# A change to a kernel

A Trainium2 kernel in Tile. Each change is traced through the code before it is run; then its result is given, and at the end why.

## The inputs

From the reference program:

~~~python
D_MODEL = 1024
BATCH = 1
SEQ = 1024
DEPTH = 2
DEC_BATCH = 8
DEC_SEQ = 1
PAST_LEN = 8192
PAGE_SIZE = 128
N_A_LAYERS = DEPTH // 2
N_B_LAYERS = DEPTH - N_A_LAYERS
A_HEADS = 8
A_DK = D_MODEL // A_HEADS
A_DV = D_MODEL // A_HEADS
A_CHUNK = 64
B_HEAD_DIM = 64
B_HEADS = D_MODEL // B_HEAD_DIM
B_KV_HEADS = 4
B_GROUP = B_HEADS // B_KV_HEADS
WINDOW = 128
BLOCK = 128
ATTN_SCALE = 1.0 / math.sqrt(B_HEAD_DIM)
N_BUCKETS = 32
MAX_DISTANCE = 128
D_FF = 4 * D_MODEL
EPS = 1e-6
NEG = -1e30
kernel_name = 'yoco_hgrn2_swa_sink_decoder'
_drawn_inputs = setup_inputs
def setup_inputs(seed: int = 0) -> dict:
    key = jax.random.key(seed)
    ks = jax.random.split(key, 24)
    f32 = jnp.float32
    d = D_MODEL
    w_buf = min(WINDOW, PAST_LEN)
    def nrm(k, shape, scale):
        return jax.random.normal(k, shape, f32) * scale
    a_in_cols = 2 * A_HEADS * A_DK + 2 * A_HEADS * A_DV
    return {
        'x_prompt': nrm(ks[0], (BATCH, SEQ, d), 1.0),
        'x_sample': nrm(ks[1], (DEC_BATCH, DEC_SEQ, d), 1.0),
        'state_hgrn': nrm(ks[2], (N_A_LAYERS, DEC_BATCH, A_HEADS, A_DK, A_DV), 0.3),
        'cache_k_win': nrm(ks[3], (DEC_BATCH, w_buf, B_KV_HEADS, B_HEAD_DIM), 1.0),
        'cache_v_win': nrm(ks[4], (DEC_BATCH, w_buf, B_KV_HEADS, B_HEAD_DIM), 1.0),
        'w_a_in': nrm(ks[5], (N_A_LAYERS, d, a_in_cols), d ** -0.5),
        'a_lb': nrm(ks[6], (N_A_LAYERS + 1, A_HEADS * A_DK), 0.5),
        'a_gnorm': 1.0 + nrm(ks[7], (N_A_LAYERS, A_DV), 0.02),
        'w_a_out': nrm(ks[8], (N_A_LAYERS, A_HEADS * A_DV, d), (A_HEADS * A_DV) ** -0.5),
        'g_mix': 1.0 + nrm(ks[9], (DEPTH, d), 0.02),
        'g_mlp': 1.0 + nrm(ks[10], (DEPTH, d), 0.02),
        'g_kv': 1.0 + nrm(ks[11], (d,), 0.02),
        'w_kv': nrm(ks[12], (d, 2 * B_KV_HEADS * B_HEAD_DIM), d ** -0.5),
        'w_b_q': nrm(ks[13], (N_B_LAYERS, d, B_HEADS * B_HEAD_DIM), d ** -0.5),
        'b_sink': nrm(ks[14], (N_B_LAYERS, B_HEADS), 0.5),
        'w_b_out': nrm(ks[15], (N_B_LAYERS, B_HEADS * B_HEAD_DIM, d), (B_HEADS * B_HEAD_DIM) ** -0.5),
        'rel_bias': nrm(ks[16], (N_BUCKETS, B_HEADS), 0.5),
        'w_up': nrm(ks[17], (DEPTH, d, D_FF), d ** -0.5),
        'w_down': nrm(ks[18], (DEPTH, D_FF, d), D_FF ** -0.5),
        'g_final': 1.0 + nrm(ks[19], (d,), 0.02),
    }
def setup_inputs(seed=0):
    import zlib
    import numpy as np
    out = dict(_drawn_inputs(seed))
    spreads = {}
    factors = {'a_gnorm': 4.24, 'g_kv': 22.423, 'b_sink': 8.0, 'g_final': 23.147, 'g_mlp': 3.61}
    for name, (base, spread) in spreads.items():
        noise = np.random.default_rng([zlib.crc32(name.encode()), seed]).standard_normal(out[name].shape)
        drawn = base * np.exp(spread * noise) if base else spread * noise
        out[name] = jnp.asarray(drawn.astype(out[name].dtype))
    for name, factor in factors.items():
        out[name] = (out[name] * factor).astype(out[name].dtype)
    return out
~~~

## The kernel

This version passes the check below. Parts that the changes do not touch are left out, as marked.

~~~python
from contextlib import ExitStack
import concourse.bass as bass
import concourse.tile as tile
from concourse import mybir
from concourse._compat import with_exitstack
from concourse.masks import make_identity
F32 = mybir.dt.float32
F32R = mybir.dt.float32r
U32 = mybir.dt.uint32
AF = mybir.ActivationFunctionType
ALU = mybir.AluOpType
PSUM = bass.MemoryType.PSUM
DRAM = bass.MemoryType.DRAM
P = 128
D = 1024
SEQ = 1024
NS = 8
T = SEQ + NS
NK = D // P
NCH = 3
CH = T // NCH
H = 8
HB = 16
KV = 4
DFF = 4096
FG = 4
# ... lines 27 to 32 stand in the diff
@with_exitstack
def trunk(ctx: ExitStack, tc: tile.TileContext, x_prompt, x_sample, state_hgrn, cache_k, cache_v,
          w_a_in, a_lb, a_gnorm, w_a_out, g_mix, g_mlp, g_kv, w_kv, w_b_q, b_sink, w_b_out,
          rel_bias, w_up, w_down, g_final, picks,
          y_prompt, y_sample, st_prompt, st_sample, kc_prompt, vc_prompt, kc_sample, vc_sample):
    nc = tc.nc
    V, S, G, PE, SY = nc.vector, nc.scalar, nc.gpsimd, nc.tensor, nc.sync
    cp = ctx.enter_context(tc.tile_pool(name="const", bufs=1))
    ap = ctx.enter_context(tc.tile_pool(name="act", bufs=NA))
    wp = ctx.enter_context(tc.tile_pool(name="wts", bufs=2))
    pp = ctx.enter_context(tc.tile_pool(name="psum", bufs=8, space=PSUM))
    dp = ctx.enter_context(tc.tile_pool(name="dram", bufs=1, space=DRAM))
    n_tile = [0]
    def uid(name):
        n_tile[0] += 1
        return f"{name}_{n_tile[0]}"
    def A(dt=F32, name="a"):
        return ap.tile([P, T], dt, tag="a", name=uid(name))
    def ps():
        return pp.tile([P, 512], F32, tag="ps", name=uid("ps"))
    CS = [slice(c * CH, (c + 1) * CH) for c in range(NCH)]
    FC = [slice(0, 384), slice(384, 768), slice(768, T)]
    HALF = (slice(0, 512), slice(512, 1024))
    def f32(t):
        return t.bitcast(F32)
    def blk(i):
        return slice(i * P, (i + 1) * P)
    setup = A(F32, "setup")
    rows, rel = setup[:57, :P], setup[:33, P:P + HB + 2 * P + 1]
    rbn = setup[:33, 480:480 + P].rearrange("p (i b h) -> p i b h", i=2, h=HB // 2)
    for r0, src in ((0, g_mix), (16, g_mlp), (32, a_lb)):
        S.dma_start(out=rows[r0:r0 + 16], in_=src.rearrange("l (k p) -> (l k) p", p=P))
    S.dma_start(out=rows[48:56], in_=g_kv.rearrange("(k p) -> k p", p=P))
    S.dma_start(out=rows[56:57], in_=a_gnorm)
    S.dma_start(out=rel[:32, :HB], in_=rel_bias)
    S.dma_start(out=rel[32:33, :HB], in_=b_sink)
    S.dma_start(out=rel[:, HB:], in_=picks)
    xin = {}
    def load_x(i):
        xin[i] = t = A(F32, "xin")
        if i < NBLK:
            SY.dma_start(out=t[:, :D], in_=x_prompt[0, blk(i), :])
        else:
            SY.dma_start(out=t[:NS, :D], in_=x_sample[:, 0, :])
# ... lines 77 to 82 left out
    V.memset(ones_d, 1.0 / D)
    eps_t = cp.tile([P, 1], F32, name="eps_t")
    V.memset(eps_t, EPS)
    o = ps()
    PE.transpose(out=o[:, :57], in_=rows, identity=ident[:57, :57])
    cols = cp.tile([P, 57], F32, name="cols")
    V.tensor_copy(out=cols, in_=o[:, :57])
    gm0, gm1, gl0, gl1, a0, a1, gkv = (cols[:, i * NK:(i + 1) * NK] for i in range(7))
# ... lines 91 to 94 left out
    for i in range(2):
        V.tensor_scalar(out=rbn[:, i], in0=rel[:, i * HG:(i + 1) * HG].unsqueeze(1).broadcast_to([33, NS, HG]),
                        scalar1=-1.0, scalar2=None, op0=ALU.mult)
    V.tensor_scalar(out=rel[:, :HB], in0=rel[:, :HB], scalar1=-1.0, scalar2=None, op0=ALU.mult)
    o = ps()
    for i in range(2):
        PE.matmul(o[:64, i * (P + 1):(i + 1) * (P + 1)], lhsT=rbn[:, i].rearrange("p b h -> p (b h)"),
                  rhs=rel[:, HB:HB + P + 1], start=True, stop=True)
    PE.matmul(o[:, 2 * P + 2:2 * P + 2 + HB], lhsT=rel[:, HB + P + 1:], rhs=rel[:, :HB], start=True, stop=True)
    bias_s = cp.tile([64, 2, P + 1], F32, name="bias_s")
    V.tensor_copy(out=bias_s, in_=o[:64, :2 * P + 2].rearrange("p (i c) -> p i c", i=2))
    nsk = cp.tile([P, HB], F32, name="nsk")
    V.tensor_copy(out=nsk, in_=o[:, 2 * P + 2:2 * P + 2 + HB])
    vrow = cp.tile([HB, 384], F32, name="vrow")
    V.memset(vrow, BIG)
    o = ps()
    PE.matmul(o[:HB, :P], lhsT=rel[:, :HB], rhs=rel[:, HB:HB + P], start=True, stop=True)
    V.tensor_copy(out=vrow[:, P:2 * P], in_=o[:HB, :P])
    scr = dp.tile([HB, P * 384], F32, name="scr")
    scr_t = scr[:, :P * 383].rearrange("h (r c) -> r h c", c=383)
    def toeplitz(g):
# ... lines 116 to 143 stand in the diff
        for i in (1, 0, 2):
            w_in_spec(i * D + h * P)
        if 1 <= h < H - 1:
            w_in_spec(3 * D + (h - 1) * P)
    w_in_spec(3 * D + (H - 2) * P)
# ... lines 149 to 159 stand in the diff
    b_order = ["k0", "v0", 0, 1, 2, 3, "k1", "v1", 4, 5, 6, 7]
    for e in b_order:
        if isinstance(e, str):
            specs.append(dict(src=w_kv, k0=0, nk=NK, c0=(0 if e[0] == "k" else 2 * P) + int(e[1]) * P, ncols=P, g=gkv))
        else:
            specs.append(dict(src=w_b_q[0], k0=0, nk=NK, c0=e * P, ncols=P, g=gm1))
    for k0 in (0, NK // 2):
        for m in range(NK // 2):
            specs.append(dict(src=w_b_out[0], k0=k0, nk=NK // 2, c0=m * 2 * P, ncols=2 * P))
    mlp_specs(1)
    taken, R = [0], None
    def want_raw(n):
        while len(raws) < min(n, len(specs)):
            raws.append(load_raw(**specs[len(raws)]))
# ... lines 174 to 190 stand in the diff
        for step in side[j:]:
            step()
    def job(xs, evac, w=None, col=0, cuts=CS, late=None):
        st = {}
        def step(k, i):
# ... lines 196 to 206 stand in the diff
                    evac(st["o"])
                else:
                    late.append(lambda: evac(st["o"]))
        n = len(xs)
        return [lambda k=k, i=i: step(k, i) for k in range(n) for i in range(3)]
    def split(t):
        h = A(F32R, "h")
        S.activation(out=h, in_=t, func=AF.Copy)
        l = A(F32R, "l")
        V.tensor_tensor(out=l, in0=t, in1=f32(h), op=ALU.subtract)
        return h, l
    def newton(dst, s_ps, r0, tmp):
        V.tensor_tensor(out=tmp, in0=r0, in1=r0, op=ALU.mult)
        V.scalar_tensor_tensor(out=tmp, in0=s_ps, scalar=EPS, in1=tmp, op0=ALU.add, op1=ALU.mult)
        V.tensor_scalar(out=tmp, in0=tmp, scalar1=-0.5, scalar2=1.5, op0=ALU.mult, op1=ALU.add)
        V.tensor_tensor(out=dst, in0=r0, in1=tmp, op=ALU.mult)
    def rstd(dst, parts, n, r0, tmp):
        o = ps()[:, :n]
        for i, t in enumerate(parts):
            PE.matmul(o, lhsT=ones_d, rhs=t, start=(i == 0), stop=(i == len(parts) - 1))
        S.activation(out=r0, in_=o, func=AF.Ln, bias=eps_t)
        S.activation(out=r0, in_=r0, func=AF.Exp, scale=-0.5)
        newton(dst, o, r0, tmp)
    class Stats:
        def __init__(self, eng):
            self.sum, self.last, self.eng = None, None, eng
        def add(self, t, last=False):
            sq = A(F32, "sq")
            S.activation(out=sq, in_=t, func=AF.Square)
            if last:
                self.last = sq
            elif self.sum is None:
                self.sum = sq
            else:
                self.eng.tensor_tensor(out=self.sum, in0=self.sum, in1=sq, op=ALU.add)
        def rstd(self):
            r0, R, tmp = A(F32, "r0"), A(F32, "R"), A(F32, "tmp")
            for cs in CS:
                rstd(R[:, cs], [t[:, cs] for t in (self.sum, self.last) if t is not None], CH, r0[:, cs], tmp[:, cs])
            return R
    want_raw(1)
    for i in range(NBLK // 2, NBLK):
        load_x(i)
    want_raw(2)
    xs = [(A(F32R, "h"), A(F32R, "l")) for _ in range(NK)]
    total, sq0 = A(F32, "total"), []
    for n, part in enumerate((2, 0, 1)):
        want_w(max(0, n - 1))
        for k in range(NK):
            o = ps()
            if part < 2:
                cs = HALF[part]
                for j in range(4):
                    PE.transpose(out=o[:, blk(j)], in_=xin[part * 4 + j][:, blk(k)], identity=ident)
            else:
                cs = slice(SEQ, T)
                PE.transpose(out=o[:, :NS], in_=xin[NBLK][:NS, blk(k)], identity=ident[:NS, :NS])
            o = o[:, :cs.stop - cs.start]
            S.activation(out=xs[k][0][:, cs], in_=o, func=AF.Copy)
# ... lines 266 to 275 left out
    V.tensor_tensor(out=am, in0=a0, in1=a1, op=ALU.max)
    V.tensor_tensor(out=a0, in0=a0, in1=am, op=ALU.subtract)
    V.tensor_tensor(out=a1, in0=a1, in1=am, op=ALU.subtract)
    S.activation(out=a0, in_=a0, func=AF.Exp)
    S.activation(out=a1, in_=a1, func=AF.Exp)
    V.tensor_tensor(out=a1, in0=a0, in1=a1, op=ALU.add)
    V.reciprocal(out=a1, in_=a1)
    lb = cp.tile([P, NK], F32, name="lb")
    V.tensor_tensor(out=lb, in0=a0, in1=a1, op=ALU.mult)
    oml = cp.tile([P, NK], F32, name="oml")
    V.tensor_scalar(out=oml, in0=lb, scalar1=-1.0, scalar2=1.0, op0=ALU.mult, op1=ALU.add)
    stats = Stats(V)
    stats.sum = total
    def opening(dense, late):
        nonlocal R
        mix(dense, [])
        R = stats.rstd()
        for f in late:
            f()
    hctx = ExitStack()
    hp = hctx.enter_context(tc.tile_pool(name="hgrn", bufs=2))
# ... lines 297 to 305 left out
    G.affine_select(out=tri_f, in_=tri_f, pattern=[[1, P]], base=0, channel_multiplier=-1,
                    compare_op=ALU.is_ge, fill=0.0)
# ... lines 308 to 319 left out
    def scaled(name, then):
        def evac(o):
# ... lines 322 to 326 left out
    def head_jobs(h, late=None):
# ... lines 328 to 375 left out
    def head_core(hd):
        h = hd.h
        st = {}
        def turned(src, key, half):
            def f():
                if half == 0:
                    st[key] = A(F32, key)
                o = ps()
                for j in range(4):
                    PE.transpose(out=o[:, blk(j)], in_=getattr(hd, src)[:, blk(half * 4 + j)], identity=ident)
                S.activation(out=st[key][:, HALF[half]], in_=o, func=AF.Copy)
# ... lines 387 to 402 left out
        def inner(half):
            def f():
                o = ps()
                a = o.rearrange("p (j t) -> p j t", t=P)
                for j in range(4):
                    jj = half * 4 + j
                    c0, c1, c2 = jj * P, jj * P + 64, (jj + 1) * P
                    PE.matmul(a[0:64, j, 0:64], lhsT=hd.ka[:, c0:c1], rhs=hd.qa[:, c0:c1], start=True, stop=True)
                    PE.matmul(a[64:128, j, 64:128], lhsT=hd.ka[:, c1:c2], rhs=hd.qa[:, c1:c2], start=True, stop=True)
                    PE.matmul(a[0:64, j, 64:128], lhsT=hd.ko[:, jj, :], rhs=hd.qo[:, jj, :], start=True, stop=True)
                m = attm[half]
                V.copy_predicated(m[0:64], tri[0:64].unsqueeze(1).broadcast_to([64, 4, P]), a[0:64])
                V.copy_predicated(m[64:128, :, 64:128], tri[64:128, 64:128].unsqueeze(1).broadcast_to([64, 4, 64]),
                                  a[64:128, :, 64:128])
            return f
        def states(half):
            def f():
                if half == 0:
                    st["s"] = A(F32, "st")
                    st["fin"] = hp.tile([P, P], F32, tag="sfin", name=uid("sfin"))
                s = st["s"]
                o = ps()
                for j in range(4):
                    jj = half * 4 + j
                    PE.matmul(o[:, blk(j)], lhsT=st["ksT"][:, blk(jj)], rhs=st["vT"][:, blk(jj)], start=True, stop=True)
                for j in range(4):
                    jj = half * 4 + j
                    if jj == 0:
                        V.tensor_copy(out=s[:, blk(1)], in_=o[:, blk(j)])
                    else:
                        V.scalar_tensor_tensor(out=st["fin"] if jj == NBLK - 1 else s[:, blk(jj + 1)], in0=s[:, blk(jj)],
                                               scalar=hd.dec[:, jj:jj + 1], in1=o[:, blk(j)], op0=ALU.mult, op1=ALU.add)
                if half:
                    G.dma_start(out=st_prompt[0, 0, h], in_=st["fin"])
# ... lines 437 to 449 left out
            def f():
                if half == 0:
                    hd.o = A(F32, "o")
                o = ps()
                for j in range(4):
                    jj = half * 4 + j
                    PE.matmul(o[:, blk(j)], lhsT=attm[half][:, j, :], rhs=st["vT"][:, blk(jj)], start=True, stop=(jj == 0))
                    if jj:
                        PE.matmul(o[:, blk(j)], lhsT=hd.qi[:, blk(jj)], rhs=st["s"][:, blk(jj)], start=False, stop=True)
                normed(hd.o[:, HALF[half]], o, P, 4)
# ... lines 460 to 471 left out
    def gate_job(hd):
# ... lines 473 to 476 left out
        return job(xs, scaled("g", got_g))
    def gate_steps(hd):
        def f(half):
            o = ps()
            if half < 2:
                cs = HALF[half]
                for j in range(4):
                    PE.transpose(out=o[:, blk(j)], in_=hd.o[:, blk(half * 4 + j)], identity=ident)
            else:
                cs = slice(SEQ, T)
                PE.transpose(out=o[:, :NS], in_=hd.so, identity=ident[:NS, :NS])
            V.tensor_tensor(out=hd.g[:, cs], in0=o[:, :cs.stop - cs.start], in1=hd.g[:, cs], op=ALU.mult)
        return [lambda i=i: f(i) for i in range(3)]
    heads = []
    for h in range(H):
        late = [] if h == 0 else None
        hd, dense = head_jobs(h, late)
        if h == 0:
            opening(dense[:6 * NK], late)
            dense = dense[6 * NK:]
        side = (gate_steps(heads[h - 2]) if h > 1 else []) + (head_core(heads[h - 1]) if h else [])
        mix(dense, side)
        heads.append(hd)
        if 1 <= h < H - 1:
            mix(gate_job(heads[h - 1]), [])
    og = []
    def split_g(h):
        og.append(split(heads[h].g))
    mix(gate_job(heads[H - 2]) + gate_job(heads[H - 1]),
        head_core(heads[H - 1]) + [lambda h=h: split_g(h) for h in range(4)] + gate_steps(heads[H - 2]))
    for f in gate_steps(heads[H - 1]):
        f()
    for h in range(4, H):
        split_g(h)
    hctx.close()
    def out_proj(ins):
        nonlocal xs, stats
        new, st = [], Stats(G)
        def evac(m):
            def f(o):
                t = A(F32, "y")
                G.tensor_tensor(out=t, in0=f32(xs[m][0]), in1=f32(xs[m][1]), op=ALU.add)
                for c, cs in enumerate(CS):
                    V.tensor_tensor(out=t[:, cs], in0=o[c], in1=t[:, cs], op=ALU.add)
                new.append(split(t))
                st.add(t, last=(m == NK - 1))
            return f
        for m in range(NK):
            mix(job(ins, evac(m)), [])
        xs, stats = new, st
# ... lines 527 to 532 stand in the diff
                for c, cs in enumerate(CS):
                    V.scalar_tensor_tensor(out=r[:, cs], in0=o[c], scalar=0.0, in1=R[:, cs], op0=ALU.max, op1=ALU.mult)
                S.activation(out=r, in_=r, func=AF.Square)
                us.append(split(r))
            return f
        def up_evac_cut(us):
            def f(o):
                r, h, l = A(F32, "r"), A(F32R, "h"), A(F32R, "l")
                for c, cs in enumerate(FC):
                    V.scalar_tensor_tensor(out=r[:, cs], in0=o[c], scalar=0.0, in1=R[:, cs], op0=ALU.max, op1=ALU.mult)
                    S.activation(out=r[:, cs], in_=r[:, cs], func=AF.Square)
                    S.activation(out=h[:, cs], in_=r[:, cs], func=AF.Copy)
# ... lines 545 to 581 stand in the diff
    bctx = ExitStack()
    bp = bctx.enter_context(tc.tile_pool(name="swa", bufs=2))
    def one(shape, name, dt=F32):
        return bp.tile(shape, dt, tag=name, bufs=1, name=name)
    newrows = dp.tile([2, NS, 2 * P], F32, name="newrows")
    qz = [one([P, NS * 64], f"qz{i}") for i in range(2)]
    for t in qz:
        V.memset(t, 0.0)
    def diag(t, h):
        return t[:, h:h + 72 * (NS - 1) + 1:72]
    keys, vals, queries, aTs = {}, {}, {}, {}
    def row_tile():
        return bp.tile([P, P], F32, tag="rows", bufs=3, name=uid("rows"))
    def cache_rows(t, jt, i, dst):
        o = ps()
        PE.transpose(out=o[:, :P], in_=t[:, SEQ - P:SEQ], identity=ident)
        PE.transpose(out=o[:NS, P:2 * P], in_=t[:, SEQ:], identity=ident)
        c, n = row_tile(), row_tile()
        V.tensor_copy(out=c, in_=o[:, :P])
        V.tensor_copy(out=n[:NS], in_=o[:NS, P:2 * P])
        G.dma_start(out=dst[0].rearrange("t h d -> t (h d)")[:, blk(jt)], in_=c)
        G.dma_start(out=newrows[i, :, blk(jt)], in_=n[:NS])
    def k_job(jt, late=None):
        def got_k(kt):
            for e in range(2):
                kh, kl = A(F32R, "KH"), A(F32R, "KL")
                own = slice(e * 64, e * 64 + 64)
                for z in range(2):
                    S.activation(out=kh[z * 64:(z + 1) * 64, :SEQ], in_=kt[own, :SEQ], func=AF.Copy)
                for z in range(2):
                    V.tensor_tensor(out=kl[z * 64:(z + 1) * 64, :SEQ], in0=kt[own, :SEQ], in1=f32(kh[own, :SEQ]),
                                    op=ALU.subtract)
                keys[2 * jt + e] = kh, kl
            cache_rows(kt, jt, 0, kc_prompt)
        return job(xs, scaled("kT", got_k), late=late)
    def v_job(jt, late=None):
        def got_v(vt):
            vh, vl = A(F32R, "VH"), A(F32R, "VL")
            for half in range(2):
                o = ps()
                for j in range(4):
                    PE.transpose(out=o[:, blk(j)], in_=vt[:, blk(half * 4 + j)], identity=ident)
                S.activation(out=vh[:, HALF[half]], in_=o, func=AF.Copy)
                V.tensor_tensor(out=vl[:, HALF[half]], in0=o, in1=f32(vh[:, HALF[half]]), op=ALU.subtract)
            vals[jt] = vh, vl
            cache_rows(vt, jt, 1, vc_prompt)
        return job(xs, scaled("vT", got_v), late=late)
    def q_job(m):
        def evac(o):
            q = A(F32, "q")
            for c, cs in enumerate(CS):
                V.scalar_tensor_tensor(out=q[:, cs], in0=o[c], scalar=-0.125, in1=R[:, cs], op0=ALU.mult, op1=ALU.mult)
            qs = []
            hh = ((m // 2) % 2) * 64
            for e in range(2):
                t = A(F32R, f"qs{e}")
                own, other = slice(e * 64, e * 64 + 64), slice((1 - e) * 64, (1 - e) * 64 + 64)
                S.activation(out=t[own, :SEQ], in_=q[own, :SEQ], func=AF.Copy)
# ... lines 640 to 647 left out
    def scores(B):
        m, i = divmod(B, NBLK)
        qs, bias = queries[m]
        k0 = 0 if i else P
# ... lines 652 to 689 left out
        S.activation(out=ph[:, t0:], in_=ov[:, t0:], func=AF.Copy)
        V.tensor_tensor(out=pl[:, t0:], in0=ov[:, t0:], in1=f32(ph[:, t0:]), op=ALU.subtract)
        phs[B] = ph, pl
    def weighted(B):
# ... lines 694 to 701 left out
        steps = []
        for t in range(0 if i else 1, 2):
            kb = i - 1 + t
            wh, wl = (v[:, kb * P + hh:kb * P + hh + 64] for v in vals[m // 4])
# ... lines 706 to 716 left out
    def window(which, i):
        cache, n, _ = caches[which]
# ... lines 719 to 721 left out
        G.dma_start(out=tb(t)[0:P - 1], in_=cache[bs, 1:P].rearrange("b t h d -> t b (h d)"))
        G.dma_start(out=tb(t)[P - 1:P], in_=newrows[n:n + 1, bs, :])
    def window_out(which, i):
        G.dma_start(out=caches[which][2][4 * i:4 * i + 4].rearrange("b t h d -> t b (h d)"), in_=tb(win[which, i]))
    def sample_steps(jt):
        st = {}
# ... lines 728 to 730 left out
            def f():
                if half == 0:
                    st["kT"] = A(F32, "kwT")
                o = ps()
                for n in range(4):
                    PE.transpose(out=o[:, blk(n)], in_=rows("k", 4 * half + n), identity=ident)
                V.tensor_copy(out=st["kT"][:, HALF[half]], in_=o)
            return f
        def sc():
# ... lines 740 to 745 left out
            nb, nk = bias_s[:, jt, :P], bias_s[:, jt, P:P + 1]
# ... lines 747 to 774 left out
    def ticks(m, extra=()):
        extra, out = list(extra), []
        for B in range(m * NBLK, (m + 1) * NBLK):
# ... lines 778 to 783 left out
            for _ in range(-(-len(extra) // left)):
                out.append(extra.pop(0))
# ... lines 786 to 789 left out
    late = []
    opening(k_job(0, late), late)
    mix(v_job(0) + q_job(0), [])
    for m, es in enumerate(([1], [2], [3, "k1"], ["v1", 4], [5], [6], [7])):
# ... lines 794 to 799 left out
        if m == 5:
            s0, s1 = sample_steps(0), sample_steps(1)
            extra = s0[:2] + s1[:2] + s0[2:] + [lambda i=i: window_out("k", i) for i in range(2)]
        if m == 6:
            extra = [lambda i=i: window_out("v", i) for i in range(2)]
        mix(dense, ticks(m, extra))
    heads_a = [split(aTs[m]) for m in range(4)]
    ys, new = [], []
    st = Stats(G)
    def add_evac(m, last):
        def f(o):
            for c, cs in enumerate(CS):
                V.tensor_tensor(out=ys[m][:, cs], in0=o[c], in1=ys[m][:, cs], op=ALU.add)
            if last:
                new.append(split(ys[m]))
                st.add(ys[m], last=(m == NK - 1))
        return f
    def half_pass(ins, last):
        dense = []
        for m in range(NK):
            def w(m=m, cell=half_w):
                if not last:
                    y = A(F32, "y")
                    G.tensor_tensor(out=y, in0=f32(xs[m][0]), in1=f32(xs[m][1]), op=ALU.add)
                    ys.append(y)
                if m % 2 == 0:
                    cell["w"] = take_w()
                return cell["w"]
            dense += job(ins, add_evac(m, last), w=w, col=(m % 2) * P)
        return dense
    half_w = {}
    first = half_pass(heads_a, False)
    side = ticks(NK - 1, s1[2:])
    for B in range(NK * NBLK, NK * NBLK + LP):
        if B - LT < NK * NBLK:
            side.append(lambda B=B: turn(B - LT))
        side.append(lambda B=B: weighted(B - LP))
    mix(first[:72], side)
    mix(first[72:], [])
    mix(half_pass([split(aTs[m]) for m in range(4, NK)], True), [])
    bctx.close()
    xs, stats = new, st
# ... lines 842 to 853 stand in the diff
            n = cs.stop - cs.start
            blocks = range(cs.start // P, -(-cs.stop // P))
            widths = [P if i < NBLK else NS for i in blocks]
            rc = cp.tile([P, 3, 3], F32, tag="rc", bufs=2, name=uid("rc"))
            def norm():
                o = ps()
                for j, w in enumerate(widths):
                    PE.matmul(o[:w, j:j + 1], lhsT=sq[:, j * P:j * P + w], rhs=ones_d[:, 0:1], start=True, stop=True)
                for p, js in ((P, [j for j, w in enumerate(widths) if w == P]), (NS, [j for j, w in enumerate(widths) if w == NS])):
                    if js:
                        c = slice(js[0], js[-1] + 1)
                        S.activation(out=rc[:p, 0, c], in_=o[:p, c], func=AF.Ln, bias=eps_t[:p])
                        S.activation(out=rc[:p, 0, c], in_=rc[:p, 0, c], func=AF.Exp, scale=-0.5)
                        newton(rc[:p, 2, c], o[:p, c], rc[:p, 0, c], rc[:p, 1, c])
            def out_block(j, i, w, t, half):
                def f():
                    o = ps()
                    for q in range(4):
                        PE.transpose(out=o[:w, blk(q)], in_=ys[half * 4 + q][:, i * P:i * P + w], identity=ident)
                    V.scalar_tensor_tensor(out=t[:w, HALF[half]], in0=o[:w], scalar=rc[:w, 2, j:j + 1],
                                           in1=gfb[:w, HALF[half]], op0=ALU.mult, op1=ALU.mult)
                    if half and i < NBLK:
                        SY.dma_start(out=y_prompt[0, blk(i), :], in_=t[:, :D])
                    elif half:
                        SY.dma_start(out=y_sample[:, 0, :], in_=t[:NS, :D])
                return f
            steps = [norm]
            for j, (i, w) in enumerate(zip(blocks, widths)):
                t = A(F32, "yo")
                steps += [out_block(j, i, w, t, half) for half in range(2)]
            return steps
        side = []
        for cs in FC:
            n = cs.stop - cs.start
            sq = A(F32, "sqc")[:, :n]
            dense = []
            def evac(m, cs=cs, n=n, sq=sq):
                def f(o):
                    y = ys[m][:, cs]
                    V.tensor_tensor(out=y, in0=o[0], in1=y, op=ALU.add)
                    if m == 0:
                        S.activation(out=sq, in_=y, func=AF.Square)
                    else:
                        t = A(F32, "sq")[:, :n]
                        S.activation(out=t, in_=y, func=AF.Square)
                        (V if m == NK - 1 else G).tensor_tensor(out=sq, in0=sq, in1=t, op=ALU.add)
                return f
            for m in range(NK):
                dense += job(us, evac(m), w=lambda m=m: ws[m // 2], col=(m % 2) * P, cuts=[cs])
            mix(dense, side)
            side = [lambda: None] * 3 + close(cs, sq)
        for f in side:
            f()
    mlp(1, final=finish)
_INS = ['x_prompt', 'x_sample', 'state_hgrn', 'cache_k_win', 'cache_v_win', 'w_a_in', 'a_lb', 'a_gnorm', 'w_a_out',
        'g_mix', 'g_mlp', 'g_kv', 'w_kv', 'w_b_q', 'b_sink', 'w_b_out', 'rel_bias', 'w_up', 'w_down', 'g_final']
# ... lines 910 to 920 left out
def kernel(**inputs):
# ... lines 922 to 928 left out
    for name in _INS:
        a = _np.ascontiguousarray(inputs[name])
        arrays[f"in_{name}_dram"] = a
        args.append(nc.dram_tensor(f"in_{name}_dram", a.shape, _mybir.dt.from_np(a.dtype), kind="ExternalInput").ap())
    a = _picks()
    arrays["picks_dram"] = a
    args.append(nc.dram_tensor("picks_dram", a.shape, _mybir.dt.from_np(a.dtype), kind="ExternalInput").ap())
    for i, shape in enumerate(_OUTS):
        args.append(nc.dram_tensor(f"out_{i}_dram", shape, F32, kind="ExternalOutput").ap())
# ... lines 938 to 941 left out
~~~

## The check

Each version is built for the chip and then run in the instruction-level simulator with its race detector on. The run must end, and the outputs must be finite and agree with the reference within bounds. A version can fail by a data race, a semaphore race, a deadlock, NaN or inf, wrong values, a read of memory that it has not written, or a refusal by the build. The simulator fills memory that was never written with NaN and refuses most reads of bytes that still belong to an earlier tile. Tile gives a tile its slot at its first write; tiles of one tag take their slots in the order in which the code first writes them, while other ready work may be reordered; a deadlock over slots is found when the kernel is built.

## Change 1, to the kernel above

~~~diff
--- before.py
+++ after.py
@@ -27,6 +27,9 @@
 NBLK = SEQ // P
 NG = DFF // (FG * P)
 NA = 36
+NR, NW = 2, 5
+TH = T // 2
+CQ = T // 4
 LT, LP = 2, 3
 EPS = 1e-6
 BIG = 1e30
@@ -116,28 +119,67 @@
         hs = slice(2 * g, 2 * g + 2)
         tc.keep_in_program_order(G.dma_start(out=scr[hs].rearrange("h (r c) -> h r c", c=384),
                                              in_=vrow[hs].unsqueeze(1).broadcast_to([2, P, 384])))
-    def load_raw(src, k0, nk, c0, ncols, **_):
-        raw = wp.tile([P, nk, ncols], F32, tag="wraw", bufs=3, name=uid("wr"))
-        SY.dma_start(out=raw, in_=src[k0 * P:(k0 + nk) * P, c0:c0 + ncols].rearrange("(k p) c -> p k c", p=P))
+    def load_raw(src, k0, nk, c0, ncols, c1=None, **_):
+        raw = wp.tile([P, NK * P], F32, tag="wraw", bufs=NR, name=uid("wr")).rearrange("p (k c) -> p k c", k=nk)
+        rows_of = src[k0 * P:(k0 + nk) * P].rearrange("(k p) c -> p k c", p=P)
+        if c1 is None:
+            SY.dma_start(out=raw, in_=rows_of[:, :, c0:c0 + ncols])
+        else:
+            SY.dma_start(out=raw[:, :, :P], in_=rows_of[:, :, c0:c0 + P])
+            SY.dma_start(out=raw[:, :, P:], in_=rows_of[:, :, c1:c1 + P])
         return raw
+    def unit(nk):
+        t = wp.tile([P, 2, NK * P // 2], F32R, tag="w", bufs=NW, name=uid("w"))
+        return t[:, 0].rearrange("p (k c) -> p k c", k=nk), t[:, 1].rearrange("p (k c) -> p k c", k=nk)
     def split_w(raw, k0, nk, ncols, g=None, uniform=None, **_):
-        hi = wp.tile([P, nk, ncols], F32R, tag="whi", name=uid("wh"))
-        lo = wp.tile([P, nk, ncols], F32R, tag="wlo", name=uid("wl"))
-        if g is not None:
-            for k in range(nk):
-                S.activation(out=hi[:, k], in_=raw[:, k], func=AF.Copy, scale=g[:, k0 + k:k0 + k + 1])
-                V.scalar_tensor_tensor(out=lo[:, k], in0=raw[:, k], scalar=g[:, k0 + k:k0 + k + 1],
-                                       in1=f32(hi[:, k]), op0=ALU.mult, op1=ALU.subtract)
-        elif uniform is not None:
-            S.activation(out=hi, in_=raw, func=AF.Copy, scale=uniform)
-            V.scalar_tensor_tensor(out=lo.rearrange("p k c -> p (k c)"), in0=raw.rearrange("p k c -> p (k c)"),
-                                   scalar=uniform, in1=f32(hi).rearrange("p k c -> p (k c)"),
-                                   op0=ALU.mult, op1=ALU.subtract)
-        else:
-            S.activation(out=hi, in_=raw, func=AF.Copy)
-            V.tensor_tensor(out=lo, in0=raw, in1=f32(hi), op=ALU.subtract)
-        return hi, lo
-    specs, raws, loaded = [], [], []
+        out = []
+        for i in range(2):
+            n = nk // 2
+            hi, lo = unit(n)
+            part = raw[:, i * n:(i + 1) * n]
+            if g is not None:
+                for j in range(n):
+                    k = k0 + i * n + j
+                    S.activation(out=hi[:, j], in_=part[:, j], func=AF.Copy, scale=g[:, k:k + 1])
+                    V.scalar_tensor_tensor(out=lo[:, j], in0=part[:, j], scalar=g[:, k:k + 1],
+                                           in1=f32(hi[:, j]), op0=ALU.mult, op1=ALU.subtract)
+            elif uniform is not None:
+                S.activation(out=hi, in_=part, func=AF.Copy, scale=uniform)
+                V.scalar_tensor_tensor(out=lo.rearrange("p k c -> p (k c)"), in0=part.rearrange("p k c -> p (k c)"),
+                                       scalar=uniform, in1=f32(hi).rearrange("p k c -> p (k c)"),
+                                       op0=ALU.mult, op1=ALU.subtract)
+            else:
+                S.activation(out=hi, in_=part, func=AF.Copy)
+                V.tensor_tensor(out=lo, in0=part, in1=f32(hi), op=ALU.subtract)
+            out += [(hi[:, j], lo[:, j]) for j in range(n)]
+        return out
+    def split_quad(raw):
+        q = {}
+        a11, a12, a21, a22 = raw[:, :2, :P], raw[:, 2:, :P], raw[:, :2, P:], raw[:, 2:, P:]
+        s1 = mlp_pool[0].tile([P, 2, P], F32, tag="s1", bufs=1, name=uid("s1"))
+        def parts(src, names):
+            if len(names) == 2:
+                hi, lo = unit(4)
+            else:
+                t = mlp_pool[0].tile([P, 2, 2, P], F32R, tag="s1w", bufs=1, name=uid("s1w"))
+                hi, lo = t[:, 0], t[:, 1]
+            S.activation(out=hi, in_=src, func=AF.Copy)
+            V.tensor_tensor(out=lo, in0=src, in1=f32(hi), op=ALU.subtract)
+            for i, n in enumerate(names):
+                q[n] = [(hi[:, 2 * i + j], lo[:, 2 * i + j]) for j in range(2)]
+        def tt(out, in0, in1, op):
+            ENG_S.tensor_tensor(out=out, in0=in0, in1=in1, op=op)
+        return q, [lambda: tt(s1, a21, a22, ALU.add),
+                   lambda: parts(raw[:, :, :P], ("a11", "a12")),
+                   lambda: tt(a21, a11, a21, ALU.subtract),
+                   lambda: tt(a11, s1, a11, ALU.subtract),
+                   lambda: tt(a12, a12, a11, ALU.subtract),
+                   lambda: parts(raw[:, :, :P], ("s2", "s4")),
+                   lambda: parts(raw[:, :, P:], ("s3", "a22")),
+                   lambda: None,
+                   lambda: parts(s1, ("s1",))]
+    specs, raws, loaded, mlp_pool, pend = [], [], [], [None], []
+    ENG_S, ENG_T = G, G
     def w_in_spec(c):
         specs.append(dict(src=w_a_in[0], k0=0, nk=NK, c0=c, ncols=P, g=gm0))
     for h in range(H):
@@ -149,11 +191,17 @@
     w_in_spec(3 * D + (H - 1) * P)
     def mlp_specs(layer):
         for g in range(NG):
-            for f in range(FG):
+            for i, f in enumerate(mlp_order(g)):
                 specs.append(dict(src=w_up[layer], k0=0, nk=NK, c0=(g * FG + f) * P, ncols=P, g=gl[layer]))
-            if layer == 0 or g < NG - 1:
-                for m in range(NK // 2):
-                    specs.append(dict(src=w_down[layer], k0=g * FG, nk=FG, c0=m * 2 * P, ncols=2 * P))
+                if i == 0 and g:
+                    for m in range(NK // 2):
+                        specs.append(dict(src=w_down[layer], k0=(g - 1) * FG, nk=FG, c0=m * P,
+                                          c1=m * P + D // 2, ncols=2 * P))
+        if layer == 0:
+            for m in range(NK // 2):
+                specs.append(dict(src=w_down[layer], k0=(NG - 1) * FG, nk=FG, c0=m * 2 * P, ncols=2 * P))
+    def mlp_order(g):
+        return (0, 2, 1, 3) if g < NG - 1 else (0, 1, 2, 3)
     for m in range(NK):
         specs.append(dict(src=w_a_out[0], k0=0, nk=NK, c0=m * P, ncols=P, uniform=gn))
     mlp_specs(0)
@@ -174,17 +222,27 @@
     def want_w(n):
         want_raw(n)
         while len(loaded) < min(n, len(specs)):
-            loaded.append(split_w(raws[len(loaded)], **specs[len(loaded)]))
+            n = len(loaded)
+            if "c1" in specs[n]:
+                q, steps = split_quad(raws[n])
+                loaded.append(q)
+                pend.extend(steps)
+            else:
+                loaded.append(split_w(raws[n], **specs[n]))
     def take_w():
         n = taken[0]
         taken[0] += 1
+        while pend:
+            pend.pop(0)()
         want_w(n + 2)
-        want_raw(n + 3)
+        want_raw(n + NR)
         return loaded[n]
     def mix(dense, side):
         j = 0
         for i, step in enumerate(dense):
             step()
+            if pend:
+                pend.pop(0)()
             while j < len(side) and (j + 1) * len(dense) <= (i + 1) * len(side):
                 side[j]()
                 j += 1
@@ -196,11 +254,11 @@
             if k == 0 and i == 0:
                 st["w"] = w() if w else take_w()
                 st["o"] = [ps()[:, :c.stop - c.start] for c in cuts]
-            hi, lo = st["w"]
+            hi, lo = st["w"][k]
             xh, xl = xs[k]
             ww, xx = ((hi, xh), (lo, xh), (hi, xl))[i]
             for c, cs in enumerate(cuts):
-                PE.matmul(st["o"][c], lhsT=ww[:, k, col:col + P], rhs=xx[:, cs],
+                PE.matmul(st["o"][c], lhsT=ww[:, col:col + P], rhs=xx[:, cs],
                           start=(k == 0 and i == 0), stop=(k == n - 1 and i == 2))
             if k == n - 1 and i == 2:
                 if late is None:
@@ -527,6 +585,8 @@
     def mlp(layer, final=None):
         nonlocal xs, stats
         ys, new, st = [], [], Stats(G)
+        mctx = ExitStack()
+        mp = mlp_pool[0] = mctx.enter_context(tc.tile_pool(name="mlp", bufs=6))
         def up_evac(us):
             def f(o):
                 r = A(F32, "r")
@@ -545,37 +605,124 @@
                     V.tensor_tensor(out=l[:, cs], in0=r[:, cs], in1=f32(h[:, cs]), op=ALU.subtract)
                 us.append((h, l))
             return f
-        def down_evac(g, m):
+        h1, h2 = slice(0, TH), slice(TH, T)
+        def M(name):
+            return mp.tile([P, T], F32R, tag="u", name=uid(name))
+        def two(src, hi, lo):
+            S.activation(out=hi, in_=src, func=AF.Copy)
+            V.tensor_tensor(out=lo, in0=src, in1=f32(hi), op=ALU.subtract)
+        def up_evac_quad(rs, pairs, side):
             def f(o):
-                if g == 0:
-                    y = A(F32, "y")
-                    G.tensor_tensor(out=y, in0=f32(xs[m][0]), in1=f32(xs[m][1]), op=ALU.add)
-                    ys.append(y)
+                r = A(F32, "r")
+                for c, cs in enumerate(CS):
+                    V.scalar_tensor_tensor(out=r[:, cs], in0=o[c], scalar=0.0, in1=R[:, cs], op0=ALU.max, op1=ALU.mult)
+                S.activation(out=r, in_=r, func=AF.Square)
+                rs.append(r)
+                if len(rs) % 2:
+                    return
+                r1, b11 = rs[-2], M("b11")
+                two(r1[:, h1], b11[:, h1], b11[:, h2])
+                b = dict(b11=(b11[:, h1], b11[:, h2]))
+                pairs.append(b)
+                def tt(out, in0, in1):
+                    ENG_T.tensor_tensor(out=out, in0=in0, in1=in1, op=ALU.subtract)
+                def both(r, at1, at2, tile_of):
+                    h, l = tile_of("h"), tile_of("l")
+                    two(r, h, l)
+                    for n, at in ((at1, h1), (at2, h2)):
+                        if n:
+                            b[n] = (h[:, at], l[:, at])
+                tt(r1[:, h1], r1[:, h2], r1[:, h1])
+                tt(r1[:, h2], r[:, h2], r1[:, h2])
+                both(r, "b21", "b22", lambda n: A(F32R, n))
+                side.append(lambda: tt(r[:, h2], r[:, h2], r1[:, h1]))
+                side.append(lambda: both(r1, "t1", "t3", lambda n: A(F32R, n)))
+                side.append(lambda: tt(r[:, h1], r[:, h1], r[:, h2]))
+                side.append(lambda: both(r, "t4", "t2", M))
+            return f
+        QUAD = ("a11 b11", "a12 b21", "s2 t2", "s1 t1", "s4 b22", "s3 t3", "a22 t4")
+        def down_quad(m, pairs):
+            st = {}
+            def step(p, c):
+                if not st:
+                    st["w"] = take_w()
+                    st["du"], st["u3"] = A(F32, "du"), A(F32, "u3")
+                a, b = p.split()
+                o = ps()[:, :CQ]
+                for k in range(2):
+                    hi, lo = st["w"][a][k]
+                    xh, xl = (t[:, c * CQ:(c + 1) * CQ] for t in pairs[k][b])
+                    for n, (ww, xx) in enumerate(((hi, xh), (lo, xh), (hi, xl))):
+                        PE.matmul(o, lhsT=ww, rhs=xx, start=(k == 0 and n == 0), stop=(k == 1 and n == 2))
+                p1, u2, u3 = (t[:, i:i + CQ] for t, i in ((st["du"], c * CQ), (st["du"], TH + c * CQ), (st["u3"], c * CQ)))
+                y11, y12, y21, y22 = (ys[m + i * NK // 2][:, j * TH + c * CQ:j * TH + (c + 1) * CQ]
+                                      for i in range(2) for j in range(2))
+                def add(out, in0, in1, eng=V):
+                    eng.tensor_tensor(out=out, in0=in0, in1=in1, op=ALU.add)
+                if a == "a11":
+                    S.activation(out=p1, in_=o, func=AF.Copy)
+                elif a == "a12":
+                    add(y11, o, y11)
+                    add(y11, y11, p1, G)
+                elif a == "s2":
+                    add(u2, o, p1)
+                elif a == "s1":
+                    add(y22, o, y22)
+                    add(y12, o, y12)
+                elif a == "s4":
+                    add(y12, o, y12)
+                    add(y12, y12, u2, G)
+                elif a == "s3":
+                    add(u3, o, u2)
+                    add(y22, y22, u3, G)
+                else:
+                    add(y21, o, y21)
+                    add(y21, y21, u3, G)
+            return [lambda p=p, c=c: step(p, c) for p in QUAD for c in range(2)]
+        def down_evac(m):
+            def f(o):
                 y = ys[m]
                 for c, cs in enumerate(CS):
                     V.tensor_tensor(out=y[:, cs], in0=o[c], in1=y[:, cs], op=ALU.add)
-                if g == NG - 1:
-                    new.append(split(y))
-                    st.add(y, last=(m == NK - 1))
+                new.append(split(y))
+                st.add(y, last=(m == NK - 1))
             return f
+        def residual(m):
+            y = A(F32, "y")
+            G.tensor_tensor(out=y, in0=f32(xs[m][0]), in1=f32(xs[m][1]), op=ALU.add)
+            ys.append(y)
+        prev, side = None, []
         for g in range(NG):
-            us = []
-            if g == 0:
-                late = []
-                opening(job(xs, up_evac(us), late=late), late)
-            for f in range(1 if g == 0 else 0, FG):
-                if final and g == NG - 1 and f == FG - 1:
-                    mix(job(xs, up_evac_cut(us), cuts=FC), [])
+            us, rs, pairs = [], [], []
+            for i, f in enumerate(mlp_order(g)):
+                nxt = []
+                evac = up_evac_quad(rs, pairs, nxt) if g < NG - 1 else up_evac(us)
+                if g == 0 and i == 0:
+                    late = []
+                    opening(job(xs, evac, late=late), late)
+                elif final and g == NG - 1 and i == FG - 1:
+                    mix(job(xs, up_evac_cut(us), cuts=FC), side)
                 else:
-                    mix(job(xs, up_evac(us)), [])
+                    if g == 0:
+                        side = side + [lambda m=m: residual(m) for m in ((0, 1, 2), (3, 4, 5), (6, 7))[i - 1]]
+                    mix(job(xs, evac), side)
+                side = nxt
+                if i == 0 and g:
+                    for m in range(NK // 2):
+                        mix(down_quad(m, prev), side)
+                        side = []
+            prev = pairs
             if layer == 0:
                 toeplitz(g)
-            if final and g == NG - 1:
-                return final(us, ys)
-            for m in range(NK):
-                if m % 2 == 0:
-                    w = take_w()
-                mix(job(us, down_evac(g, m), w=lambda: w, col=(m % 2) * P), [])
+        if final:
+            final(us, ys)
+            mctx.close()
+            return
+        for m in range(NK):
+            if m % 2 == 0:
+                w = take_w()
+            mix(job(us, down_evac(m), w=lambda: w, col=(m % 2) * P), [])
+        mctx.close()
         xs, stats = new, st
     out_proj(og)
     mlp(0)
@@ -842,12 +989,12 @@
     def finish(us, ys):
         ws = []
         for s in range(NK // 2):
-            raw = wp.tile([P, FG, 2 * P], F32, tag="wraw", bufs=3, name=uid("wr"))
+            raw = wp.tile([P, NK * P], F32, tag="wraw", bufs=NR, name=uid("wr")).rearrange("p (k c) -> p k c", k=FG)
             SY.dma_start(out=raw, in_=w_down[1][DFF - FG * P:, s * 2 * P:(s + 1) * 2 * P].rearrange("(k p) c -> p k c", p=P))
             hi, lo = (A(F32R, n)[:, :FG * 2 * P].rearrange("p (k c) -> p k c", k=FG) for n in ("wh", "wl"))
             S.activation(out=hi, in_=raw, func=AF.Copy)
             V.tensor_tensor(out=lo, in0=raw, in1=f32(hi), op=ALU.subtract)
-            ws.append((hi, lo))
+            ws.append([(hi[:, k], lo[:, k]) for k in range(FG)])
         gfb = A(F32, "gfb")
         S.dma_start(out=gfb[:, :D], in_=g_final.rearrange("(o d) -> o d", o=1).broadcast_to([P, D]))
         def close(cs, sq):
~~~

### Trace

1. The hunks in order.
 - Constants: `NR, NW = 2, 5`, `TH` = 516, `CQ` = 258. `NA = 36` stays.
 - `load_raw`: tag `wraw`, 2 slots, with an optional second column block `c1`.
 - `unit`/`split_w`: tag `w`, 5 slots of [P, 2, 512] F32R, returning a list of per-k (hi, lo).
 - `split_quad`: Winograd sums of a weight quad, in place in `raw`, with `s1` and `s1w` in `mlp_pool`.
 - `mlp_specs`/`mlp_order`: a new order of weights.
 - `want_w`/`take_w`/`mix`: a `pend` queue.
 - `job`: indexes `st["w"][k]`.
 - `mlp`: pool `mlp` (tag `u`, 6 slots), `up_evac_quad`, `down_quad`, `residual`, `down_evac`.
 - `finish`: `ws` as lists of pairs.

2. Weight shapes. For `nk=8, ncols=128`, each half has n=4 and `unit(4)` gives [P, 4, 128]. For `nk=4, ncols=256`, n=2 gives [P, 2, 256]. `raw` holds 1024 columns in either view. `ww[:, col:col + P]` on a [P, 256] entry with col 0 or 128 stays inside it. `finish` builds [P, 256] pairs for k in 0..3, which the same `job` reads. Shapes agree.

3. Is the spec order the take order? For g=0 the specs are f 0, 2, 1, 3. For g=1 they are f=0, then four quads of g=0, then 2, 1, 3. The loop runs job i=0, then `down_quad(m, prev)` for m=0..3, then the rest, the same order. For g=7 the order is 0, then the quads of g=6, then 1, 2, 3. Layer 0 then takes four 256-wide units of g=7, and layer 1 leaves them to `finish`. The orders match.

4. Is the algebra right? `split_quad` leaves s1=a21+a22, s3=a11-a21, s2=s1-a11, s4=a12-s2, and `parts` reads a11 and a12 before they are overwritten. The `up_evac_quad` steps give t1=b12-b11, t3=b22-b12, t2=b22-t1, t4=b21-t2. Pairs (0,2) and (1,3) put f 0, 1 in the first contraction half and 2, 3 in the second, as `raw[:, :2]` and `raw[:, 2:]` do. The products give y11+=P1+P2, u2=P1+P(s2), y12+=P(s1)+P(s4)+u2, u3=u2+P(s3), y22+=P(s1)+u3, y21+=P(a22·t4)+u3. With that sign of t4, this is Winograd's form. Column quarters of 258 tile 1032 exactly, and 258 fp32 fit one 2 KiB bank. The arithmetic closes.

5. Engines: the G operations in the added lines touch `s1`, `raw`, `r`, `xs`, `y`, `p1`, `u2`, `u3`, all in SBUF. Every operation that reads `o` is on S or V, and takes one PSUM input. That respects the Trainium skill's page on PSUM, where GpSimd has no access.

6. Space per partition: act 36·4128 = 148608; wts 2·4096 + 5·4096 = 28672; mlp 6·4128 + 1024 + 2048 = 27840. The sum is 205120. The Trainium skill's SBUF page leaves about 208 KiB, so about 7,700 remains for `const`. The visible tiles there (`cols` 228, `bias_s` 1032, `nsk` 64, `vrow` 1536, `lb`, `oml`, `rc` and small ones) come to about 3 KiB, plus the identity and `ones_d` of 512 each. Lines 77 to 82, 91 to 94 and 308 to 319 are left out, so the total is not complete; what is printed fits.

7. Tag `w`, 5 slots. A quad takes three units: (a11, a12), (s2, s4), (s3, a22). At the take of quad n, its three units exist and quad n+1 is put in `pend`, with one step popped per dense step. The first two units of n+1 fill slots four and five. The third waits for the release of n's (a11, a12), last read by dense step 3, traced before the seventh popped step. `s1w`, one slot, is rewritten at the ninth popped step, after n's s1 products at dense steps 6 and 7. This tag moves.

8. Tag `u`, 6 slots. Per pair there is b11 plus the h and l of (t4, t2), so two pairs use six. The next b11 is written at i=1 of the next group, after the quads that read the six. It just fits.

9. Tag `a`, 36 slots, a middle group (g=3). Held during the quads of g=2: `xs` 16, since jobs i=1..3 still read it; `R` 1; `ys` 8; per prev pair the h, l of (b21, b22) and of (t1, t3), 4 each, so 8. That is 33. Job i=0 has left one `r`, making 34. `du` and `u3` make 36. The count is exactly full and it goes on: on the next m the old `du` and `u3` are free.

10. The last group, g=7, is different: `evac = up_evac_quad(rs, pairs, nxt) if g < NG - 1 else up_evac(us)`. `up_evac` ends in `us.append(split(r))`, and `split` makes two `A` tiles, h and l, which live until the final down projection. First question: at that evac the previous pair's `r` is still in use by the fourth side step, traced after dense step 23, so 16+1+8+8+1 = 34, and new r, h, l ask for 37. That alone is no deadlock: the side step writes tag `u`, is ready, and may run ahead, freeing the old `r` for `l`.

11. Then come the quads of g=6: 33 as in step 9, plus h and l of `us[0]` is 35. `du` gets its slot at the a11 evacuation: 36. `u3` has its first write at `add(u3, o, u2)` in the s3 step and needs a 37th. Can anything be released before it?
 - The four operand pairs are read again by `down_quad(1..3)`.
 - `xs` and `R` are read by jobs i=1..3, whose evacuations first write an `r` of the same tag, behind `u3` in order.
 - `ys` is added to until the end.
 - `us[0]` is read only in the down pass.
 - `du` holds u2, which this very instruction reads.

 None is free.

12. Could reordering get round it? The next `a` tile in order after `u3` is `du` of m=1, which must wait its turn. Its evacuations and those of s2 and s3 hold PSUM tiles, so work runs ahead at most until they hold all 8 banks, and none of it completes a last read of the 36 tiles. The wait is a cycle: `u3` waits for a release that follows `u3`. It occurs in layer 0 at g=7, m=0, on every schedule, and the slot allocation meets it at build time.

13. Weighing: algebra, weight order, tags `w` and `u`, and engine operands close. The space total is near the limit with unseen constants, a lesser risk. The act pool needs 37 slots at g=7 with `NA = 36`. The forecast is a deadlock over slots of tag `a`, found while the kernel is built.

Verdict before the run: it deadlocks (chance of passing: 7 in 100).

### Result

The version deadlocked.

~~~text
DeadlockException: Deadlock detected!
Tile u3_1538_12682 (needed by I-12792, InstTensorTensor from kernel.py::661) is waiting for a slot of tag 'a' of pool 'act' (bufs=36); all of that tag's slots are held by R_694_6094, du_1537_12681, h_1496_12339, h_1504_12403, h_1517_12558, h_1528_12623, h_1531_12669, h_614_5313, h_624_5407, h_634_5502, h_644_5597, h_654_5692, h_664_5787, h_674_5882, h_684_5989, l_1497_12340, l_1505_12404, l_1518_12559, l_1529_12624, l_1532_12671, l_615_5315, l_625_5409, l_635_5504, l_645_5599, l_655_5694, l_665_5789, l_675_5884, l_685_5991, y_706_6175, y_707_6201, y_712_6241, y_723_6330, y_724_6341, y_726_6357 [cut]
Tile wr_1620_13253 (needed by I-13254, InstDMACopy from kernel.py::126) is waiting for a slot of tag 'wraw' of pool 'wts' (bufs=2); all of that tag's slots are held by wr_1579_12965, wr_1601_13109.
Tile s1w_1595_13061 (needed by I-13062, InstActivation from kernel.py::166) is waiting for a slot of tag 's1w' of pool 'mlp' (bufs=1); all of that tag's slots are held by s1w_1573_12917.
Tile ps_1577_12947 (needed by I-12948, InstMatmult from kernel.py::656) is waiting for a slot of tag 'ps' of pool 'psum' (bufs=8); all of that tag's slots are held by ps_1553_12785, ps_1554_12794, ps_1561_12827, ps_1562_12836, ps_1566_12867, ps_1567_12876, ps_1575_12929, ps_1576_12938.
Tile w_1590_13028 (needed by I-13029, InstActivation from kernel.py::166) is waiting for a slot of tag 'w' of pool 'wts' (bufs=5); all of that tag's slots are held by w_1548_12752, w_1563_12844, w_1568_12884, w_1570_12896, w_1585_12988.
If the tiles on a line above must be live at the same time, raise bufs= for their tag or give some of them another tag.
  line 1085, in kernel: with _tile.TileContext(nc) as tc:
~~~

## Trying a fix

Step 11 found this fault. The tag `a` line prints 34 of 36 holders before its cut: `R`, `du_1537`, 13 `h`, 13 `l`, six `y`; two more `y` fit. `u3_1538` is the 37th. `p1` is dead after s2, so `u3` can reuse its half of `du`.

~~~diff
--- before.py
+++ after.py
@@ -647,5 +647,5 @@
                 if not st:
                     st["w"] = take_w()
-                    st["du"], st["u3"] = A(F32, "du"), A(F32, "u3")
+                    st["du"] = A(F32, "du")
                 a, b = p.split()
                 o = ps()[:, :CQ]
@@ -655,5 +655,5 @@
                     for n, (ww, xx) in enumerate(((hi, xh), (lo, xh), (hi, xl))):
                         PE.matmul(o, lhsT=ww, rhs=xx, start=(k == 0 and n == 0), stop=(k == 1 and n == 2))
-                p1, u2, u3 = (t[:, i:i + CQ] for t, i in ((st["du"], c * CQ), (st["du"], TH + c * CQ), (st["u3"], c * CQ)))
+                p1, u2, u3 = (st["du"][:, i:i + CQ] for i in (c * CQ, TH + c * CQ, c * CQ))
                 y11, y12, y21, y22 = (ys[m + i * NK // 2][:, j * TH + c * CQ:j * TH + (c + 1) * CQ]
                                       for i in range(2) for j in range(2))
~~~

During the quads at g=7 the tag `a` count is 33, plus `us[0]`'s two, plus `du`: 36 of 36. `u3` overwrites `p1` only in s3, after a12 and s2 have read it in the same quarter, and Tile orders those accesses. No space is added. The waits on `ps`, `w`, `s1w` and `wraw` look downstream. What remains is the exactly full pool, the unseen `const` tiles, and layer 1, which the first fault hid. Passing is likelier than not. Chance of passing: 77 in 100.

The patched version passed the check.

The run confirms that 36 slots suffice once `u3` shares `p1`'s half of `du`; the patched version was not run on a chip. The patch cures the fault and keeps all seven products. `du` now stays held through the a22 step, so in group 7 the next quad's `du` waits for that. The half of `u2`, whose last read is the very add that writes `u3`, is another place for `u3`.

## Why change 1 failed

At a tile's first write its tag must have a free slot, or get one from a release that does not itself have to wait for that write. The rule that the first write takes the slot, in code order per tag, comes from the check's text. Before the change no quad pass ran between the up jobs: the down pass followed all four, made no `du` or `u3`, and added into `ys` in place, so the group's 16 `xs`, `R`, eight `y` and eight split tiles left three slots free.

On a chip. The build stops while the instructions are being ordered, so no program exists and nothing reaches a chip.

The trace in hindsight. The forecast was right. Steps 9 to 12 decided it, and they hold. Step 10 rightly let its own 37 pass, since the waiting fourth side step writes tag `u`; both tiles of the split did get slots. Step 6 rested on left-out lines for the `const` total; the message reports no space refusal, and the patched version, which passed, leaves every pool's size as it was. Step 7's close count for `w` and `s1w` holds: the patched version passed with both tags untouched, so their lines in the message were consequences.

To carry over. When a change fills a slot tag exactly, recount the live tiles in the first and last loop groups, where another branch (here `up_evac` in place of `up_evac_quad`) may keep more tiles alive across the same inner work.
